# A change to a kernel

A Trainium2 kernel in raw Bass. Each change is traced through the code before it is run; then its result is given, and at the end why.

## The inputs

From the reference program:

~~~python
D_MODEL = 1024
BATCH = 1
SEQ = 512
DEPTH = 2
DEC_BATCH = 8
DEC_SEQ = 8
PAST_LEN = 512
PAGE_SIZE = 128
N_A_LAYERS = DEPTH // 2
N_B_LAYERS = DEPTH - N_A_LAYERS
HGRN_EXPAND = 128
H_A = D_MODEL // HGRN_EXPAND
DK_A = HGRN_EXPAND
DV_A = D_MODEL // H_A
CHUNK_A = 64
H_B = 16
HD_B = D_MODEL // H_B
Q_BLOCK = 128
D_FF = 4 * D_MODEL
EPS = 1e-6
SB_BIAS_INIT = -6.0
kernel_name = 'yoco_hgrn2_stickbreaking_decoder_step'
_drawn_inputs = setup_inputs
def setup_inputs(seed: int = 0) -> dict:
    key = jax.random.key(seed)
    ks = jax.random.split(key, 24)
    f32 = jnp.float32
    n_pages = PAST_LEN // PAGE_SIZE
    n_used = DEC_BATCH * n_pages
    n_pool = n_used + max(n_used // 4, 1)
    nrm = jax.random.normal
    page_table = jax.random.permutation(ks[0], n_pool)[:n_used].reshape(DEC_BATCH, n_pages).astype(jnp.int32)
    return {
        'x_prompt': nrm(ks[1], (BATCH, SEQ, D_MODEL), f32),
        'x_sample': nrm(ks[2], (DEC_BATCH, DEC_SEQ, D_MODEL), f32),
        'state_hgrn': 0.5 * nrm(ks[3], (N_A_LAYERS, DEC_BATCH, H_A, DK_A, DV_A), f32),
        'cache_k': nrm(ks[4], (n_pool, PAGE_SIZE, H_B, HD_B), f32),
        'cache_v': nrm(ks[5], (n_pool, PAGE_SIZE, H_B, HD_B), f32),
        'page_table': page_table,
        'lb_logits': 0.5 * nrm(ks[6], (N_A_LAYERS + 1, D_MODEL), f32),
        'w_in_a': nrm(ks[7], (N_A_LAYERS, D_MODEL, 4 * D_MODEL), f32) * D_MODEL ** -0.5,
        'g_onorm_a': 1.0 + 0.02 * nrm(ks[8], (N_A_LAYERS, D_MODEL), f32),
        'w_out_a': nrm(ks[9], (N_A_LAYERS, D_MODEL, D_MODEL), f32) * D_MODEL ** -0.5,
        'w_kv': nrm(ks[10], (D_MODEL, 2 * D_MODEL), f32) * D_MODEL ** -0.5,
        'g_kv': 1.0 + 0.02 * nrm(ks[11], (D_MODEL,), f32),
        'w_q_b': nrm(ks[12], (N_B_LAYERS, D_MODEL, D_MODEL), f32) * D_MODEL ** -0.5,
        'w_out_b': nrm(ks[13], (N_B_LAYERS, D_MODEL, D_MODEL), f32) * D_MODEL ** -0.5,
        'sb_bias': SB_BIAS_INIT + 0.1 * nrm(ks[19], (N_B_LAYERS, H_B), f32),
        'w_up': nrm(ks[14], (DEPTH, D_MODEL, D_FF), f32) * D_MODEL ** -0.5,
        'w_down': nrm(ks[15], (DEPTH, D_FF, D_MODEL), f32) * D_FF ** -0.5,
        'g_mix': 1.0 + 0.02 * nrm(ks[16], (DEPTH, D_MODEL), f32),
        'g_mlp': 1.0 + 0.02 * nrm(ks[17], (DEPTH, D_MODEL), f32),
        'g_final': 1.0 + 0.02 * nrm(ks[18], (D_MODEL,), f32),
    }
def setup_inputs(seed=0):
    import zlib
    import numpy as np
    out = dict(_drawn_inputs(seed))
    spreads = {}
    factors = {'g_onorm_a': 15.601,
     'g_kv': 21.85,
     'sb_bias': 64.0,
     'g_final': 24.414,
     'g_mlp': 4.853,
     'w_q_b': 8.0,
     'w_out_b': 8.0}
    for name, (base, spread) in spreads.items():
        noise = np.random.default_rng([zlib.crc32(name.encode()), seed]).standard_normal(out[name].shape)
        drawn = base * np.exp(spread * noise) if base else spread * noise
        out[name] = __import__('jax').numpy.asarray(drawn.astype(out[name].dtype))
    for name, factor in factors.items():
        out[name] = (out[name] * factor).astype(out[name].dtype)
    return out
~~~

## The kernel

This version passes the check below. Parts that the changes do not touch are left out, as marked.

~~~python
from contextlib import ExitStack
import concourse.bass as bass
from concourse import mybir
from concourse.alu_op_type import AluOpType as ALU
ACT = mybir.ActivationFunctionType
F32 = mybir.dt.float32
F32R = mybir.dt.float32r
U32 = mybir.dt.uint32
I32 = mybir.dt.int32
P = 128
DM = 1024
NB = DM // P
SEQ = 512
NSEQ = 8
NEW = 8
SMP = NSEQ * NEW
T = SEQ + SMP
HALF = T // 2
CH = 128
NCH = SEQ // CH
# ... lines 21 to 27 left out
CLAMP = -43.0
NEG = -1e30
SCALE = HD ** -0.5
LEVELS = [1, 2, 4, 8, 16, 32, 64]
N_LV = len(LEVELS)
SMP_LEVELS = 3
BK = 32
NQ = P // BK
SMALL = [m for m in LEVELS if m < BK]
N_SM = len(SMALL)
LB0, LB1, GON, GKV, GMIX0, GMIX1, GMLP0, GMLP1, GFIN = range(0, 72, 8)
class Count:
    def __init__(self, sem, base=0, i=0, per=0):
        self.sem, self.base, self.i, self.per, self.k = sem, base, i, per, 0
# ... lines 42 to 49 left out
def yoco_step(nc, x_prompt, x_sample, state_hgrn, cache_k, cache_v, page_table, lb_logits, w_in_a,
# ... lines 51 to 53 left out
    with ctx:
# ... lines 55 to 65 left out
        def arena(start, items):
            out = []
            for name, shape, dt in items:
                t, start = sb_at(name, shape, dt, start)
                out.append(t)
            return out
        ident = sb("ident", [P, P])
        ones = sb("ones", [P, P])
        ones_r = sb("ones_r", [P, P], F32R)
        tri_r = sb("tri_r", [P, P], F32R)
        ident_r = sb("ident_r", [P, P], F32R)
        gT = sb("gT", [P, 72])
# ... lines 78 to 80 left out
        eps_t = sb("eps_t", [P, 1])
# ... lines 82 to 84 left out
        neg_r = sb("neg_r", [P, P], F32R)
# ... lines 86 to 92 left out
        rstd = sb("rstd", [P, T])
        hT = sb("hT", [P, NB, T])
        wraw0, whi0, wlo0 = sb("wraw0", [P, 8, 256]), sb("whi0", [P, 8, 256], F32R), sb("wlo0", [P, 8, 256], F32R)
        slot1_at = top[0]
        wraw1, whi1, wlo1 = sb("wraw1", [P, 8, 256]), sb("whi1", [P, 8, 256], F32R), sb("wlo1", [P, 8, 256], F32R)
        wraw, whi, wlo = [wraw0, wraw1], [whi0, whi1], [wlo0, wlo1]
        xa_at = top[0]
        xa_hi = sb("xa_hi", [P, NB, T], F32R)
        xa_lo = sb("xa_lo", [P, NB, T], F32R)
        xb_at = top[0]
# ... lines 103 to 110 stand in the diff
        ar1 = ar + 4 * (N_SM + 1) * BK + 64
        (clf, qq, clo, t1, t2, tq, to, vT, oh, K0, K1, Q0, Q1, Fg, sgg, S, Amat, Ac, As, VK, Vblk, St0, Sn,
         *tot) = arena(
            ar1, [(n, [P, T], F32) for n in ["clf", "qq", "clo", "t1", "t2", "tq", "to", "vT", "oh", "K0",
# ... lines 115 to 122 stand in the diff
        UOFF = {3: 0, 2: 128, 1: 384, 0: 768}
        qT_at = (limit - NB * T * 4) // 64 * 64
        (qT,) = arena(qT_at, [("qT", [P, NB, T], F32)])
        attn_o = qT
        (kf, vf, khi, klo, qhi, qlo, kr, vr, uh0, ul0, ul1, Am0, tl0, tl1, tl2, tl3) = arena(
# ... lines 128 to 146 left out
        acc = [ps(f"acc{s}", [P, 2, 512]) for s in range(2)]
        pL = ps("pL", [P, 2, 512])
        pM = ps("pM", [P, 512])
        pO = ps("pO", [P, 512])
        TB, ZB = acc[1][:, 0, :], acc[1][:, 1, :]
        def sem(name):
            return ctx.enter_context(nc.semaphore(name))
        raw_landed = [sem(f"raw_landed{s}") for s in range(2)]
        hi_done = sem("hi_done")
        lo_done = sem("lo_done")
        unit_done = sem("unit_done")
        acc_free = [sem(f"acc_free{a}") for a in range(2)]
# ... lines 159 to 165 stand in the diff
        act_const = sem("act_const")
        vec_T = sem("vec_T")
        lbs = sem("lbs")
        lbs_act = sem("lbs_act")
        xT_full = sem("xT_full")
        xT_read = sem("xT_read")
        n_sq, n_tot, n_sum, n_rs, n_xf, n_hi = (sem(n) for n in ("n_sq", "n_tot", "n_sum", "n_rs", "n_xf", "n_hi"))
# ... lines 173 to 179 left out
        s0_landed, state_stored = sem("s0_landed"), sem("state_stored")
# ... lines 181 to 184 left out
        tri_done = sem("tri_done")
# ... lines 186 to 201 left out
        block = ctx.enter_context(nc.Block())
        U_IN, U_OUT, U_MLP0 = 0, 4 * NB, 5 * NB
        U_Q = U_MLP0 + 2 * FCH * NB
# ... lines 205 to 219 stand in the diff
        w_q_v = w_q_b.rearrange("l (k p) n -> p (l k) n", p=P)
        w_ob_v = w_out_b.rearrange("l (k p) n -> p (l k) n", p=P)
        w_up_v = [w_up[n].rearrange("(k p) n -> p k n", p=P) for n in range(2)]
# ... lines 223 to 226 left out
        def accv(a):
            return acc[a][:, :, 0:HALF]
        def t2v(t):
            return t[:].rearrange(tok2, a=2)
# ... lines 231 to 234 left out
        def _(sp):
            def panel(s, Pn, halves, first=False):
                if not first:
                    sp.wait_ge(lo_done, Pn - 1)
                for dst, src in halves:
                    sp.dma_start(dst, src).then_inc(raw_landed[s], 16)
            def plain(s, w, col):
                return [(wraw[s][:, 4 * q:4 * q + 4, :], w(q)[:, :, bass.ds(col, 256)]) for q in range(2)]
            def w_in_halves(s, h):
                parts = [(1, 0), (2, 3)][s]
                return [(wraw[s][:, :, n * P:(n + 1) * P], w_in_v[:, :, part, bass.ts(h, P)])
                        for n, part in enumerate(parts)]
            def square(Pb, w):
# ... lines 248 to 255 stand in the diff
            square(U_OUT // 2, lambda q: w_out_v[:, 4 * q:4 * q + 4, :])
            def mlp(n, Ub):
                with sp.Fori(0, FCH) as c:
                    with sp.Fori(0, 2) as i:
# ... lines 260 to 334 left out
            for n in range(SEQ // P + 1):
# ... lines 336 to 338 left out
                else:
                    sp.dma_start(y_sample.rearrange("s n d -> (s n) d"), yrow[n % 2][0:SMP, :]).then_inc(y_stored[n % 2], 16)
            sp.wait_ge(y_stored[0], 48)
            sp.wait_ge(y_stored[1], 32)
            sp.wait_ge(kv_stored, 64 * NPAIR)
            sp.wait_ge(state_stored, 32 * NB)
        @block.gpsimd
        def _(pool):
            chain = Count(pool_chain)
            def link(ins):
                pool.wait_ge(pool_chain, chain.inc(ins))
            link(pool.memset(ident[:], 0.0))
            link(pool.affine_select(out=ident[:], in_=ident[:], compare_op=ALU.not_equal, fill=1.0, base=0,
                                    pattern=[[-1, P]], channel_multiplier=1))
            pool.memset(ones[:], 1.0).then_inc(pool_const, 1)
# ... lines 354 to 366 stand in the diff
                link(pool.tensor_copy(masks[rows, N_SM, :], ident[rows, rows]))
            for n in range(2):
                rows = slice(BK * n, BK * n + BK)
                v = seqmask[rows]
                link(pool.memset(v, 1.0))
# ... lines 372 to 375 left out
            for t, w, n in ((row_head, NEW, H_B), (row_pair, 2 * NEW, NPAIR)):
                link(pool.memset(t[:], 1.0))
                link(pool.affine_select(out=t[:], in_=t[:], compare_op=ALU.is_ge, fill=0.0, base=0,
# ... lines 379 to 384 stand in the diff
            link(pool.memset(neg_f[:], 0.0))
            link(pool.affine_select(out=neg_f[:], in_=neg_f[:], compare_op=ALU.is_ge, fill=NEG, base=-1,
                                    pattern=[[1, P]], channel_multiplier=-1))
            link(pool.memset(neg_s[:], 0.0))
            link(pool.affine_select(out=neg_s[:], in_=neg_s[:], compare_op=ALU.is_ge, fill=NEG, base=-1,
                                    pattern=[[1, SMP]], channel_multiplier=-1))
            v = neg_s[:].rearrange("p (s n) -> p s n", n=NEW)
            pool.affine_select(out=v, in_=v, compare_op=ALU.is_ge, fill=NEG, base=0,
                               pattern=[[-NEW, NSEQ], [0, NEW]], channel_multiplier=1).then_inc(pool_const, 1)
# ... lines 394 to 405 stand in the diff
                    pool.wait_ge(kv_hi, 2 * j + a + 1)
                    for k in range(0, 8, 4):
                        ins = pool.tensor_tensor(wlo0[:, k:k + 4, cols], wraw0[:, k:k + 4, cols],
                                                 whi0[:, k:k + 4, cols].bitcast(F32), ALU.subtract)
                    ins.then_inc(kv_lo, 1)
            split_low(U_OB // 2, U_END // 2)
        @block.scalar
        def _(act):
            act.preload_act_table_set("natural_log_exp_and_others")
            def wsplit(s, Pn, n_use, first=False):
                act.wait_ge(raw_landed[s], 32 * n_use)
                if not first:
                    act.wait_ge(unit_done, 2 * Pn - 2)
                act.activation(whi[s][:], wraw[s][:], ACT.Copy).then_inc(hi_done, 1)
            act.dma_start(vec_rows[0:16, :], lb_logits.rearrange("a (m p) -> (a m) p", p=P)).then_inc(vec_landed, 16)
            for r, v in ((GON, g_onorm_a), (GMIX0, g_mix), (GMLP0, g_mlp)):
                n = v.shape[0] * NB
                act.dma_start(vec_rows[r:r + n, :], v.rearrange("a (m p) -> (a m) p", p=P)).then_inc(vec_landed, 16)
# ... lines 424 to 442 stand in the diff
                    act.activation(nrm[:, m, :], hT[:, m, :], ACT.Square).then_inc(n_sq, 1)
            def norm_rstd(call):
                act.wait_ge(n_sum, call + 1)
                act.activation(rstd[:].rearrange(tok2, a=2), pL[:, :, 0:HALF], ACT.Ln, scale=1.0 / DM,
# ... lines 447 to 459 stand in the diff
                    act.activation(dst[:, m, :], hT[:, m, :], ACT.Copy, scale=gT[:, g + m:g + m + 1]).then_inc(n_hi, 1)
                    act.activation(nrm[:, m, :], hT[:, m, :], ACT.Square).then_inc(n_sq, 1)
            def h_block(U):
                return lambda m: act.wait_ge(acc_free[m % 2], (U + m) // 2 + 2)
            def last_and_norm(Pd, Ub, call, app, g):
# ... lines 465 to 468 left out
                scaled_blocks(h_block(Ub), call, app, g, xa_hi, 0, 3)
                panel_split(3)
                scaled_blocks(h_block(Ub), call, app, g, xa_hi, 3, 5)
                panel_split(4)
# ... lines 473 to 503 stand in the diff
                act.wait_ge(unit_done, 4 * h + 3)
                act.activation(t2v(vT), accv(0), ACT.Copy).then_inc(acc_free[0], 1)
            def values_T(p):
# ... lines 507 to 509 left out
            def small_blocks(p):
                act.wait_ge(L_free[0], 7 * p + 4)
                for i in range(NQ):
                    rows = slice(BK * i, BK * i + BK)
                    act.activation(Amat[rows, :, rows], Ac[rows, 0:NCH, :], ACT.Copy).then_inc(a_blocks, 1)
                for i in range(2):
                    rows = slice(BK * i, BK * i + BK)
                    act.activation(As[rows, rows], Ac[rows, NCH, :], ACT.Copy).then_inc(a_blocks, 1)
            def level_32(p):
                act.wait_ge(L_full, 14 * p + 8)
                for i in (0, 2):
                    rows = slice(BK * i, BK * i + BK)
# ... lines 522 to 540 left out
            def out_rstd(q):
# ... lines 542 to 545 left out
                act.activation(rstd[:, SEQ:T], pM[:, SMP:2 * SMP], ACT.Ln, scale=1.0 / P,
                               bias=eps_t[:, 0:1]).then_inc(o_rs, 1)
# ... lines 548 to 557 left out
            def head(h, par, products, finish):
                p, q = h - 1, h - 2
                if finish:
                    out_rstd(q)
                if products:
                    values_T(p)
                    wsplit(1, 2 * h + 1, h + 1)
                    gate_og(p)
                if finish:
                    out_hi(q)
                    act.dma_start(St0[:], state_hgrn[0][:, bass.ds(p, 1)].rearrange("s a k v -> k (s a) v")
                                  ).then_inc(s0_landed, 16)
                if par is not None:
                    gate_f(h)
                    wsplit(0, 2 * h + 2, h + 2)
                    gate_q(h)
                if products:
                    small_blocks(p)
                    level_32(p)
                    level_64(p)
                    keys_T(p)
                if par is not None:
# ... lines 580 to 587 stand in the diff
            head(NB, None, True, True)
            out_rstd(NB - 1)
            out_hi(NB - 1)
            last_and_norm(U_OUT // 2, U_OUT, n_norm["mlp0"], n_app["mlp0"], GMLP0)
            def mlp(Ub, Hb, Xh):
                def hidden(c):
                    with act.Fori(0, 2) as i:
                        for s in range(2):
                            for a in range(2):
                                n = Hb + NB * c + 4 * i + 2 * s + a
                                act.wait_ge(acc_free[a], Ub // 2 + 8 * c + 2 * i + s + 2)
                                act.wait_ge(x_ready, Xh + NB * c + 4 * i + 2 * s + a - 1)
                                act.activation(sqr_t[a][:], relu_t[a][:], ACT.Square).then_inc(sqr_done, 1)
# ... lines 601 to 638 left out
            def q_new_rows(j):
# ... lines 640 to 642 left out
                for hh in range(2):
                    rows = slice(64 * hh, 64 * hh + 64)
# ... lines 645 to 753 left out
            for n in range(SEQ // P + 1):
# ... lines 755 to 760 left out
                act.activation(yrow[n % 2][0:w, 0:512], pL[0:w, 0, :], ACT.Copy).then_inc(y_read, 1)
        @block.vector
        def _(dve):
            def lo_part(dst, hi, full, sem_hi, count):
                dve.wait_ge(sem_hi, count)
                dve.tensor_tensor(dst, full, hi.bitcast(F32), ALU.subtract).then_inc(x_ready, 1)
# ... lines 767 to 783 stand in the diff
            dve.reciprocal(small[:, NB:2 * NB], small[:, 0:NB]).then_inc(lbs, 1)
            dve.wait_ge(lbs, 5)
            dve.tensor_tensor(small[:, 2 * NB:3 * NB], small[:, 2 * NB:3 * NB], small[:, NB:2 * NB], ALU.mult).then_inc(lbs, 1)
# ... lines 787 to 811 stand in the diff
            def forget_mid(h):
                dve.wait_ge(fz_act, 4 * h + 2)
                dve.wait_ge(acc_free[0], 2 * h + 2)
                dve.tensor_tensor(t2[:], clf[:], t1[:], ALU.add).then_inc(fz_dve, 1)
                dve.wait_ge(fz_act, 4 * h + 3)
                dve.tensor_scalar(Fg[:], Fg[:], omlb[:, bass.ds(h, 1)], lb[:, bass.ds(h, 1)], ALU.mult, ALU.add
                                  ).then_inc(fz_dve, 1)
            def forget_keys(h, par):
                dve.wait_ge(fz_act, 4 * h + 4)
                dve.tensor_scalar(K[par][:], t2[:], omlb[:, bass.ds(h, 1)], None, ALU.mult).then_inc(fz_dve, 1)
            def query_in(h):
                dve.wait_ge(unit_done, 4 * h + 2)
                dve.tensor_scalar(t2v(qq), accv(1), CLAMP, None, ALU.max).then_inc(acc_free[1], 1)
            def query_out(h, par):
                dve.wait_ge(q_act, 3 * h + 3)
                dve.wait_ge(acc_free[1], 2 * h + 2)
                dve.tensor_tensor(qq[:], qq[:], tq[:], ALU.mult).then_inc(q_dve, 1)
                dve.wait_ge(q_dve, 2 * h + 1)
                dve.wait_ge(fz_dve, 3 * h + 2)
                dve.tensor_tensor(Q[par][:], qq[:], Fg[:], ALU.mult).then_inc(q_dve, 1)
# ... lines 832 to 878 left out
            def states(p):
                dve.wait_ge(lev_up, 21 * p + 21)
                dve.wait_ge(L_full, 14 * p + 11)
                for n in range(NCH):
                    kv = pL[:, 0, n * P:(n + 1) * P]
# ... lines 884 to 887 left out
                    ins = dve.scalar_tensor_tensor(out=S[:, n, :], in0=S[:, n - 1, :], scalar=tot[-1][:, n:n + 1], in1=kv,
                                                   op0=ALU.mult, op1=ALU.add)
                    ins.then_inc(s_chain if n < NCH - 1 else L_free[0], 1)
            def sample_states(p):
                dve.wait_ge(sn_scaled, p + 1)
                for n in range(2):
                    dve.wait_ge(L_full, 14 * p + 12 + n)
                    dve.tensor_tensor(Sn[:, 4 * n:4 * n + 4, :], Sn[:, 4 * n:4 * n + 4, :],
                                      pL[:, 1 - n, :].rearrange("p (s v) -> p s v", v=P), ALU.add).then_inc(L_free[1 - n], 1)
            def out_norm(q):
                dve.wait_ge(o_rs, 2 * q + 2)
                dve.tensor_tensor(oh[:, 0:SEQ], pO[:], rstd[:, 0:SEQ], ALU.mult).then_inc(o_norm, 1)
                dve.tensor_tensor(oh[:, SEQ:T], pM[:, 0:SMP], rstd[:, SEQ:T], ALU.mult).then_inc(M_free, 1)
# ... lines 901 to 903 left out
                dve.tensor_tensor(oh[:], oh[:], sgg[:], ALU.mult).then_inc(o_out, 1)
            def out_lo(q):
                lo_part(xb_lo[:, bass.ds(q, 1), :].rearrange("p a t -> p (a t)"),
                        xb_hi[:, bass.ds(q, 1), :].rearrange("p a t -> p (a t)"), oh[:], ho_hi, q + 1)
# ... lines 908 to 914 stand in the diff
                if products:
                    level_into_A(p, 1)
                    fold(p, pp, 0)
                    level_into_A(p, 2)
                    gate_out(p)
                if finish:
                    out_lo(q)
                if products:
                    fold(p, pp, 1)
                if par is not None:
                    forget_in(h)
                if products:
                    level_into_A(p, 3)
                    fold(p, pp, 2)
                    level_into_A(p, 4)
                if par is not None:
                    forget_mid(h)
                if products:
                    fold(p, pp, 3)
                    level_into_A(p, 5)
                if par is not None:
                    forget_keys(h, par)
                if products:
                    fold(p, pp, 4)
                if par is not None:
                    query_in(h)
                if products:
                    level_into_A(p, 6)
                    fold(p, pp, 5)
                    fold(p, pp, 6)
                    sample_decay(p, finish)
                if par is not None:
                    query_out(h, par)
                if products:
# ... lines 949 to 957 stand in the diff
                head(2 * i + 1, 1, True, True)
            head(NB, None, True, True)
            out_norm(NB - 1)
            out_lo(NB - 1)
            def add_to_h(Ub):
                with dve.Fori(0, 4) as i:
                    for a in range(2):
# ... lines 965 to 974 stand in the diff
                    dve.wait_ge(unit_done, Ub + m + 1)
                    dve.tensor_tensor(hv, hv, accv(m % 2), ALU.add).then_inc(acc_free[m % 2], 1)
                    if m and g is not None:
                        scaled_low(app, g, m - 1, xa_hi, xa_lo)
# ... lines 979 to 1020 left out
            def queries(s):
                wait(dve, zS_full, 2 * s)
                for hh in range(2):
                    rows = slice(64 * hh, 64 * hh + 64)
# ... lines 1025 to 1251 left out
        def _(pe):
            def unit(s, a, Pn, x_hi, x_lo, Xb):
                unit_part(s, a, Pn, x_hi, x_lo, Xb, 0, 8)
            def unit_part(s, a, Pn, x_hi, x_lo, Xb, k0, k1):
# ... lines 1256 to 1264 left out
                if k1 == 8:
                    last.then_inc(unit_done, 1)
            def panel(s, Pn, x_hi, x_lo, Xb):
                pe.wait_ge(lo_done, Pn + 1)
                for a in range(2):
                    unit(s, a, Pn, x_hi, x_lo, Xb)
            def square(Ub, x_hi, x_lo, Xb):
                with pe.Fori(0, 2) as i:
# ... lines 1273 to 1300 stand in the diff
                if not isinstance(p, int) or 7 * p + n // 2:
                    pe.wait_ge(L_free[n % 2], 7 * p + n // 2)
            def values_T(p):
                bank_free(0, p)
                pe.wait_ge(acc_free[0], 2 * p + 3)
# ... lines 1306 to 1350 left out
            def sample_states(p):
# ... lines 1352 to 1354 left out
                for n in range(2):
                    rows = slice(BK * n, BK * n + BK)
# ... lines 1357 to 1399 left out
            def projections(h):
                def fill(n0, n1):
                    for n in range(n0, n1):
                        (s, a), k = divmod(n // 8, 2), n % 8
                        if (a, k) == (0, 0):
# ... lines 1405 to 1412 stand in the diff
                head_products(2 * i, 0, projections(2 * i + 1), HEAD_AT)
            OUT_ORDER = [(a, k) for a in range(2) for k in range(NB - 2)] + [(0, NB - 2), (1, NB - 2)]
            def out_fill(n0, n1):
                for n in range(n0, n1):
                    a, k = OUT_ORDER[n]
                    if n == 0:
                        pe.wait_ge(lo_done, U_OUT // 2 + 1)
# ... lines 1420 to 1665 left out
~~~

## The check

Each version is built for the chip and then run in the instruction-level simulator with its race detector on. The run must end, and the outputs must be finite and agree with the reference within bounds. A version can fail by a data race, a semaphore race, a deadlock, NaN or inf, wrong values, a read of memory that it has not written, or a refusal by the build. The simulator fills memory that was never written with NaN and refuses most reads of bytes that still belong to an earlier tile.

## Change 1, to the kernel above

~~~diff
--- before.py
+++ after.py
@@ -103,8 +103,6 @@
         xb_hi = sb("xb_hi", [P, NB, T], F32R)
         xb_lo = sb("xb_lo", [P, NB, T], F32R)
         ar = top[0]
-        tri_f, neg_f, wide = arena(xb_at + NB * T * 4 + T * 4, [("tri_f", [P, P], F32), ("neg_f", [P, P], F32),
-                                                                ("wide", [P, N_SM, P], F32)])
         x_rows, xs_rows = arena(xb_at, [("x_rows", [P, SEQ // P, DM], F32), ("xs_rows", [SMP, DM], F32)])
         vec_rows, bias_row = arena(xa_at, [("vec_rows", [72, P], F32), ("bias_row", [1, H_B], F32)])
         masks, seqmask = arena(ar, [("masks", [P, N_SM + 1, BK], F32), ("seqmask", [SMP, NSEQ // 2], F32)])
@@ -115,8 +113,13 @@
                                              "K1", "Q0", "Q1", "Fg", "sgg"]]
             + [("S", [P, NCH, P], F32), ("Amat", [P, NCH, P], F32), ("Ac", [P, NCH + 1, BK], F32), ("As", [SMP, SMP], F32), ("VK", [P, 2, 5, P], F32),
                ("Vblk", [SMP, NSEQ // 2, P], F32), ("St0", [P, NSEQ, P], F32), ("Sn", [P, NSEQ, P], F32)]
-            + [(f"tot{2 * m}", [P, (T if m < 8 else SEQ) // (2 * m)], F32) for m in LEVELS])
+            + [(f"tot{2 * m}", [P, (T if m < 8 else SEQ) // (2 * m)], F32) for m in LEVELS]
+            + [("tri_f", [P, P], F32), ("neg_f", [P, P], F32), ("wide", [P, N_SM, P], F32),
+               ("diag", [P, NCH + 1, P], F32), ("x_ss", [P, NCH + 1], F32), ("x_rs", [P, NCH + 1], F32)])
+        tot, (tri_f, neg_f, wide, diag, x_ss, x_rs) = tot[:N_LV], tot[N_LV:]
         K, Q = [K0, K1], [Q0, Q1]
+        xn = [oh, K1, Q1, sgg]
+        (x_sq,) = arena(ar1, [("x_sq", [P, DM], F32)])
         TOT_S = tot[SMP_LEVELS - 1][:, SEQ // NEW:T // NEW]
         GROUPS = [[(3, 0), (2, 128)], [(1, 0)], [(0, 0)]]
         GCOL, GW = [0, 384, 768], [384, 384, 512]
@@ -159,7 +162,10 @@
         x_ready = sem("x_ready")
         vec_landed = sem("vec_landed")
         bias_landed = sem("bias_landed")
-        x_landed = sem("x_landed")
+        x_landed = [sem(f"x_landed{c}") for c in range(NCH + 1)]
+        f_landed, first_hi, first_lo = sem("f_landed"), sem("first_hi"), sem("first_lo")
+        x_ss_done, x_rs_done, diag_done, rs0_full, rs0_read, clamped = (sem(n) for n in (
+            "x_ss_done", "x_rs_done", "diag_done", "rs0_full", "rs0_read", "clamped"))
         pool_const = sem("pool_const")
         pool_chain = sem("pool_chain")
         dve_const = sem("dve_const")
@@ -205,15 +211,15 @@
         U_OB = U_Q + NB
         U_MLP1 = U_OB + NB
         U_END = U_MLP1 + 2 * FCH * NB
-        X_N0, X_HG, X_N1 = 0, NB, 2 * NB
-        X_HID0 = 3 * NB
+        X_F, X_N0, X_HG, X_N1 = 0, NB, 2 * NB, 3 * NB
+        X_HID0 = 4 * NB
         X_Q = X_HID0 + FCH * NB
         X_KV = X_Q + NB
         X_OB = X_KV + NB
         X_N3 = X_OB + NB
         X_HID1 = X_N3 + NB
-        n_norm = {"mix0": 0, "mlp0": 1, "mix1": 2, "mlp1": 3, "final": 4}
-        n_app = {"mix0": 0, "mlp0": 1, "q": 2, "kv": 3, "mlp1": 4, "final": 5}
+        n_norm = {"mlp0": 0, "mix1": 1, "mlp1": 2, "final": 3}
+        n_app = {"first": 0, "mix0": 1, "mlp0": 2, "q": 3, "kv": 4, "mlp1": 5}
         w_in_v = w_in_a.rearrange("l (k p) (g n) -> p (l k) g n", p=P, g=4)
         w_out_v = w_out_a.rearrange("l (k p) n -> p (l k) n", p=P)
         w_kv_v = w_kv.rearrange("(k p) (g n) -> p k g n", p=P, g=2)
@@ -248,8 +254,15 @@
                 with sp.Fori(0, 2) as i:
                     for s in range(2):
                         panel(s, Pb + 2 * i + s, plain(s, w, 512 * i + 256 * s))
-            for s in range(2):
-                panel(s, s, w_in_halves(s, 0), first=True)
+            def x_chunk(c):
+                sp.dma_start(x_rows[:, c, :], x_prompt[0, c * P:(c + 1) * P, :]).then_inc(x_landed[c], 16)
+            sp.dma_start(xs_rows[:], x_sample.rearrange("s n d -> (s n) d")).then_inc(x_landed[NCH], 16)
+            x_chunk(0)
+            sp.dma_start(wraw0[:, :, 0:P], w_in_v[:, :, 1, 0:P]).then_inc(f_landed, 16)
+            for c in range(1, NCH):
+                x_chunk(c)
+            panel(0, 0, [(wraw0[:, 4 * q:4 * q + 4, P:2 * P], w_in_v[:, 4 * q:4 * q + 4, 0, 0:P]) for q in range(2)], first=True)
+            panel(1, 1, w_in_halves(1, 0), first=True)
             with sp.Fori(1, NB) as h:
                 for s in range(2):
                     panel(s, 2 * h + s, w_in_halves(s, h))
@@ -354,13 +367,27 @@
             link(pool.memset(wide[:], 0.0))
             for n, m in enumerate(SMALL):
                 link(pool.memset(wide[:, n, :].rearrange("p (b j) -> p b j", j=2 * m)[:, :, m:2 * m], 1.0))
-            for n, m in enumerate(SMALL):
+            def level_mask(n, m):
                 nb = P // (2 * m)
                 v = wide[:, n, :].rearrange("p (b j) -> p b j", j=2 * m)
                 link(pool.affine_select(out=v, in_=v, compare_op=ALU.is_ge, fill=0.0, base=0,
                                         pattern=[[-2 * m, nb], [0, 2 * m]], channel_multiplier=1))
                 link(pool.affine_select(out=v, in_=v, compare_op=ALU.is_ge, fill=0.0, base=m - 1,
                                         pattern=[[2 * m, nb], [0, 2 * m]], channel_multiplier=-1))
+            level_mask(0, SMALL[0])
+            pool.wait_ge(first_hi, 1)
+            for k in range(0, 8, 2):
+                ins = pool.tensor_tensor(wlo0[:, k:k + 2, 0:P], wraw0[:, k:k + 2, 0:P], whi0[:, k:k + 2, 0:P].bitcast(F32),
+                                         ALU.subtract)
+            ins.then_inc(first_lo, 1)
+            pool.wait_ge(raw_landed[0], 32)
+            link(pool.tensor_copy(whi0[:, :, P:2 * P], wraw0[:, :, P:2 * P]))
+            for k in range(0, 8, 2):
+                ins = pool.tensor_tensor(wlo0[:, k:k + 2, P:2 * P], wraw0[:, k:k + 2, P:2 * P],
+                                         whi0[:, k:k + 2, P:2 * P].bitcast(F32), ALU.subtract)
+            ins.then_inc(lo_done, 1)
+            for n in range(1, N_SM):
+                level_mask(n, SMALL[n])
             for i in range(NQ):
                 rows = slice(BK * i, BK * i + BK)
                 link(pool.tensor_copy(masks[rows, 0:N_SM, :], wide[rows, :, rows]))
@@ -379,6 +406,13 @@
                                         pattern=[[-w, n]], channel_multiplier=1))
                 link(pool.affine_select(out=t[:], in_=t[:], compare_op=ALU.is_ge, fill=0.0, base=w - 1,
                                         pattern=[[w, n]], channel_multiplier=-1))
+            def split_low_panel(s, Pn):
+                pool.wait_ge(hi_done, Pn)
+                for k in range(0, 8, 2):
+                    ins = pool.tensor_tensor(wlo[s][:, k:k + 2, :], wraw[s][:, k:k + 2, :],
+                                             whi[s][:, k:k + 2, :].bitcast(F32), ALU.subtract)
+                ins.then_inc(lo_done, 1)
+            split_low_panel(1, 1)
             link(pool.memset(tri_f[:], 1.0))
             link(pool.affine_select(out=tri_f[:], in_=tri_f[:], compare_op=ALU.is_ge, fill=0.0, base=0,
                                     pattern=[[-1, P]], channel_multiplier=1))
@@ -394,12 +428,8 @@
             def split_low(P0, P1):
                 with pool.Fori(P0 // 2, P1 // 2) as i:
                     for s in range(2):
-                        pool.wait_ge(hi_done, 2 * i + s + 1)
-                        for k in range(0, 8, 2):
-                            ins = pool.tensor_tensor(wlo[s][:, k:k + 2, :], wraw[s][:, k:k + 2, :],
-                                                     whi[s][:, k:k + 2, :].bitcast(F32), ALU.subtract)
-                        ins.then_inc(lo_done, 1)
-            split_low(0, U_OB // 2)
+                        split_low_panel(s, 2 * i + s)
+            split_low(2, U_OB // 2)
             with pool.Fori(0, NPAIR) as j:
                 for a in range(2):
                     cols = slice(a * P, (a + 1) * P)
@@ -424,19 +454,30 @@
             for r, v in ((GKV, g_kv), (GFIN, g_final)):
                 act.dma_start(vec_rows[r:r + NB, :], v.rearrange("(m p) -> m p", p=P)).then_inc(vec_landed, 16)
             act.dma_start(bias_row[:], sb_bias).then_inc(bias_landed, 16)
-            act.dma_start(x_rows[:], x_prompt.rearrange("a (c p) d -> p (a c) d", p=P)).then_inc(x_landed, 16)
-            act.dma_start(xs_rows[:], x_sample.rearrange("s n d -> (s n) d")).then_inc(x_landed, 16)
-            act.dma_start(St0[:], state_hgrn[0, :, 0].rearrange("s k v -> k s v")).then_inc(s0_landed, 16)
-            for s in range(2):
-                wsplit(s, s, 1, first=True)
-            act.wait_ge(pool_const, 1)
-            act.activation(ones_r[:], ones[:], ACT.Copy).then_inc(act_const, 1)
-            act.activation(ident_r[:], ident[:], ACT.Copy).then_inc(act_const, 1)
+            def x_squares(c):
+                w = P if c < NCH else SMP
+                rows = x_rows[:, c, :] if c < NCH else xs_rows[:]
+                act.wait_ge(x_landed[c], 16)
+                act.activation(x_sq[0:w, :], rows, ACT.Square, accum_out=x_ss[0:w, c:c + 1]).then_inc(x_ss_done, 1)
+            act.wait_ge(dve_const, 1)
+            x_squares(NCH)
+            x_squares(0)
+            act.wait_ge(f_landed, 16)
+            act.activation(whi0[:, :, 0:P], wraw0[:, :, 0:P], ACT.Copy).then_inc(first_hi, 1)
+            for c in range(1, NCH):
+                x_squares(c)
+            act.wait_ge(dve_const, 3)
+            for m in range(NB):
+                act.wait_ge(xT_read, 2 * NCH if m < 4 else 2 * NCH + 1)
+                act.activation(xb_hi[:, m, :], hT[:, m, :], ACT.Copy, scale=gT[:, GMIX0 + m:GMIX0 + m + 1]).then_inc(n_hi, 1)
+            act.wait_ge(x_ss_done, NCH + 1)
+            act.activation(x_rs[:], x_ss[:], ACT.Ln, scale=1.0 / DM, bias=eps_t[:, 0:1]).then_inc(x_rs_done, 1)
+            act.wait_ge(x_rs_done, 1)
+            act.activation(x_rs[:], x_rs[:], ACT.Exp, scale=-0.5).then_inc(x_rs_done, 1)
             act.wait_ge(lbs, 3)
             act.activation(small[:, 2 * NB:4 * NB], small[:, 0:2 * NB], ACT.Exp).then_inc(lbs_act, 1)
-            for m in range(NB):
-                act.wait_ge(xT_full, m + 1)
-                act.activation(hT[:, m, 0:SEQ], pL[:, m % 2, :], ACT.Copy).then_inc(xT_read, 1)
+            wsplit(1, 1, 1, first=True)
+            act.dma_start(St0[:], state_hgrn[0, :, 0].rearrange("s k v -> k s v")).then_inc(s0_landed, 16)
             def squares(ready, m0=0, m1=NB):
                 for m in range(m0, m1):
                     ready(m)
@@ -447,13 +488,6 @@
                                bias=eps_t[:, 0:1]).then_inc(n_rs, 1)
                 act.wait_ge(n_rs, 2 * call + 1)
                 act.activation(rstd[:], rstd[:], ACT.Exp, scale=-0.5).then_inc(n_rs, 1)
-            def norm_hi(app, dst):
-                for m in range(NB):
-                    act.wait_ge(n_xf, NB * app + m + 1)
-                    act.activation(dst[:, m, :], nrm[:, m, :], ACT.Copy).then_inc(n_hi, 1)
-            def x_block(m):
-                act.wait_ge(xT_read, NB)
-                act.wait_ge(dve_const, 4)
             def scaled_blocks(ready, call, app, g, dst, m0, m1):
                 for m in range(m0, m1):
                     ready(m)
@@ -473,31 +507,25 @@
                 scaled_blocks(h_block(Ub), call, app, g, xa_hi, 5, NB)
                 panel_split(5)
                 norm_rstd(call)
-            squares(x_block)
-            norm_rstd(0)
-            norm_hi(0, xa_hi)
-            act.wait_ge(pool_const, 2)
-            act.activation(tri_r[:], tri_f[:], ACT.Copy).then_inc(tri_done, 1)
-            act.activation(neg_r[:], neg_f[:], ACT.Copy).then_inc(tri_done, 1)
             def log_chain(src, dst, c, want):
                 act.wait_ge(*want)
                 act.wait_ge(c.sem, c.inc(act.activation(dst[:], src[:], ACT.Exp, scale=-1.0)))
                 act.wait_ge(c.sem, c.inc(act.activation(dst[:], dst[:], ACT.Ln, bias=1.0)))
             def gate_f(h):
                 c = Count(fz_act, 0, h, 4)
-                log_chain(clf, t1, c, (acc_free[0], 2 * h + 2))
+                log_chain(clf, t1, c, (clamped, 1) if isinstance(h, int) and h == 0 else (acc_free[0], 2 * h + 2))
                 c.inc(act.activation(Fg[:], t1[:], ACT.Exp, scale=-1.0))
                 act.wait_ge(fz_dve, 3 * h + 1)
                 c.inc(act.activation(t2[:], t2[:], ACT.Exp, scale=-1.0))
                 c.end()
             def gate_q(h):
                 c = Count(q_act, 0, h, 3)
-                log_chain(qq, tq, c, (acc_free[1], 2 * h + 2))
+                log_chain(qq, tq, c, (clamped, 2) if isinstance(h, int) and h == 0 else (acc_free[1], 2 * h + 2))
                 c.inc(act.activation(tq[:], tq[:], ACT.Exp, scale=-1.0))
                 c.end()
             def gate_og(h):
                 c = Count(og_act, 0, h, 3)
-                log_chain(clo, to, c, (acc_free[1], 2 * h + 3))
+                log_chain(clo, to, c, (clamped, 3) if isinstance(h, int) and h == 0 else (acc_free[1], 2 * h + 3))
                 c.inc(act.activation(to[:], to[:], ACT.Exp, scale=-1.0))
                 c.end()
             def values(h):
@@ -580,8 +608,21 @@
                     values(h)
                 if products:
                     out_squares(p)
-            head(0, 0, False, False)
+            def xa_blocks(m0, m1):
+                for m in range(m0, m1):
+                    act.wait_ge(n_xf, m + 1)
+                    act.activation(xa_hi[:, m, :], xn[m % 4][:], ACT.Copy).then_inc(n_hi, 1)
+            gate_f(0)
+            xa_blocks(0, 4)
+            wsplit(0, 2, 2)
+            gate_q(0)
+            xa_blocks(4, NB)
+            act.activation(ones_r[:], ones[:], ACT.Copy).then_inc(act_const, 1)
+            act.activation(ident_r[:], ident[:], ACT.Copy).then_inc(act_const, 1)
             head(1, 1, True, False)
+            act.wait_ge(pool_const, 2)
+            act.activation(tri_r[:], tri_f[:], ACT.Copy).then_inc(tri_done, 1)
+            act.activation(neg_r[:], neg_f[:], ACT.Copy).then_inc(tri_done, 1)
             with act.Fori(1, NB // 2) as i:
                 head(2 * i, 0, True, True)
                 head(2 * i + 1, 1, True, True)
@@ -767,17 +808,39 @@
             for n in range(2):
                 dve.memset(start_mark[0:1, n:n + 1], 0.0).then_inc(sqr_done, 1)
             dve.memset(eps_t[:], EPS).then_inc(acc_free[0], 1)
+            dve.memset(x_ss[:], 1.0).then_inc(dve_const, 1)
             dve.memset(Amat[:], 0.0).then_inc(acc_free[1], 1)
             dve.memset(Ac[:], 0.0)
-            dve.memset(As[:], 0.0).then_inc(dve_const, 1)
+            dve.memset(As[:], 0.0)
+            dve.wait_ge(xT_full, 1)
+            dve.tensor_copy(hT[:, :, SEQ:T], pM[:].rearrange("p (m t) -> p m t", t=SMP)).then_inc(xT_read, 1)
+            def x_block(c, b):
+                bank = (pL, acc[1])[c % 2]
+                dve.wait_ge(xT_full, 2 * c + b + 2)
+                dve.tensor_copy(hT[:, 4 * b:4 * b + 4, c * P:(c + 1) * P], bank[:, b, :].rearrange("p (m t) -> p m t", t=P)
+                                ).then_inc(xT_read, 1)
+            for c in range(NCH - 1):
+                for b in range(2):
+                    x_block(c, b)
             dve.wait_ge(vec_T, 1)
             dve.tensor_copy(gT[:], pO[:, 0:72]).then_inc(dve_const, 1)
             dve.tensor_copy(bias_h[:], pO[:, 72:72 + H_B]).then_inc(dve_const, 1)
-            dve.wait_ge(dve_const, 2)
+            dve.wait_ge(dve_const, 3)
             dve.tensor_tensor(small[:, 2 * NB:3 * NB], gT[:, LB0:LB0 + NB], gT[:, LB1:LB1 + NB], ALU.max).then_inc(lbs, 1)
             dve.wait_ge(lbs, 1)
             dve.tensor_tensor(small[:, 0:NB], gT[:, LB0:LB0 + NB], small[:, 2 * NB:3 * NB], ALU.subtract).then_inc(lbs, 1)
             dve.tensor_tensor(small[:, NB:2 * NB], gT[:, LB1:LB1 + NB], small[:, 2 * NB:3 * NB], ALU.subtract).then_inc(lbs, 1)
+            for b in range(2):
+                x_block(NCH - 1, b)
+            def scaled_low(app, g, m, hi, lo):
+                dve.wait_ge(n_hi, NB * app + m + 1)
+                dve.scalar_tensor_tensor(out=lo[:, m, :], in0=hT[:, m, :], scalar=gT[:, g + m:g + m + 1],
+                                         in1=hi[:, m, :].bitcast(F32), op0=ALU.mult, op1=ALU.subtract).then_inc(x_ready, 1)
+            for m in range(NB):
+                scaled_low(n_app["first"], GMIX0, m, xb_hi, xb_lo)
+            dve.wait_ge(x_rs_done, 2)
+            for c in range(NCH + 1):
+                dve.tensor_scalar(diag[:, c, :], ident[:], x_rs[:, c:c + 1], None, ALU.mult).then_inc(diag_done, 1)
             dve.wait_ge(lbs_act, 1)
             dve.tensor_tensor(small[:, 0:NB], small[:, 2 * NB:3 * NB], small[:, 3 * NB:4 * NB], ALU.add).then_inc(lbs, 1)
             dve.wait_ge(lbs, 4)
@@ -787,25 +850,20 @@
             dve.tensor_tensor(omlb[:], small[:, 3 * NB:4 * NB], small[:, NB:2 * NB], ALU.mult).then_inc(lbs, 1)
             dve.wait_ge(lbs, 6)
             dve.tensor_scalar(lb[:], small[:, 2 * NB:3 * NB], 2.0 ** -60, None, ALU.max).then_inc(lbs, 1)
-            dve.wait_ge(xT_full, NB + 1)
-            dve.tensor_copy(hT[:, :, SEQ:T], pM[:].rearrange("p (m t) -> p m t", t=SMP)).then_inc(dve_const, 1)
-            def norm_apply(call, app, g, hi, lo):
-                dve.wait_ge(n_rs, 2 * call + 2)
-                for m in range(NB + 2):
-                    if m < NB:
-                        dve.scalar_tensor_tensor(out=nrm[:, m, :], in0=hT[:, m, :], scalar=gT[:, g + m:g + m + 1],
-                                                 in1=rstd[:], op0=ALU.mult, op1=ALU.mult).then_inc(n_xf, 1)
-                    if m >= 2:
-                        dve.wait_ge(n_xf, NB * app + m - 1)
-                        lo_part(lo[:, m - 2, :], hi[:, m - 2, :], nrm[:, m - 2, :], n_hi, NB * app + m - 1)
             def add_square(call, m):
                 dve.wait_ge(n_sq, NB * call + m + 1)
                 if m > 1:
                     dve.wait_ge(n_tot, (NB - 1) * call + m - 1)
                 dve.tensor_tensor(nrm[:, 0, :], nrm[:, 0, :], nrm[:, m, :], ALU.add).then_inc(n_tot, 1)
-            for m in range(1, NB):
-                add_square(0, m)
-            norm_apply(n_norm["mix0"], n_app["mix0"], GMIX0, xa_hi, xa_lo)
+            def first_gate(dst, a, n, unit):
+                dve.wait_ge(unit_done, unit)
+                dve.tensor_tensor(t2v(dst), accv(a), t2v(rstd), ALU.mult).then_inc(acc_free[a], 1)
+                dve.wait_ge(acc_free[a], (unit - 1) // 2 + 2)
+                dve.tensor_scalar(dst[:], dst[:], CLAMP, None, ALU.max).then_inc(clamped, 1)
+                dve.wait_ge(clamped, n)
+            def first_values():
+                dve.wait_ge(unit_done, 3)
+                dve.tensor_tensor(t2v(vT), accv(0), t2v(rstd), ALU.mult).then_inc(acc_free[0], 1)
             def forget_in(h):
                 dve.wait_ge(unit_done, 4 * h + 1)
                 dve.tensor_scalar(t2v(clf), accv(0), CLAMP, None, ALU.max).then_inc(acc_free[0], 1)
@@ -908,7 +966,9 @@
             def head(h, par, products, finish):
                 p, q = h - 1, h - 2
                 pp = (h + 1) % 2 if par is None else 1 - par
-                if products:
+                if products and isinstance(p, int) and p == 0:
+                    first_gate(clo, 1, 3, 4)
+                elif products:
                     gate_in(p)
                 if finish:
                     out_norm(q)
@@ -949,9 +1009,38 @@
                     sample_values(p)
                     states(p)
                     sample_states(p)
+            def xa_scaled(m):
+                if m >= 4:
+                    dve.wait_ge(n_hi, NB * n_app["mix0"] + m - 3)
+                dve.scalar_tensor_tensor(out=xn[m % 4][:], in0=hT[:, m, :], scalar=gT[:, GMIX0 + m:GMIX0 + m + 1],
+                                         in1=rstd[:], op0=ALU.mult, op1=ALU.mult).then_inc(n_xf, 1)
+            def xa_low(m):
+                dve.wait_ge(n_xf, m + 1)
+                lo_part(xa_lo[:, m, :], xa_hi[:, m, :], xn[m % 4][:], n_hi, NB * n_app["mix0"] + m + 1)
+            dve.wait_ge(rs0_full, 1)
+            dve.tensor_copy(rstd[:, 0:SEQ], pL[:, 0, :]).then_inc(rs0_read, 1)
+            dve.tensor_copy(rstd[:, SEQ:T], pL[:, 1, 0:SMP]).then_inc(rs0_read, 1)
+            dve.wait_ge(rs0_read, 2)
+            first_gate(clf, 0, 1, 1)
+            for m in range(4):
+                xa_scaled(m)
+            dve.wait_ge(lbs, 8)
+            forget_mid(0)
+            xa_low(0)
+            forget_keys(0, 0)
+            xa_low(1)
+            first_gate(qq, 1, 2, 2)
+            for m in range(4, 6):
+                xa_scaled(m)
+                xa_low(m - 2)
+            query_out(0, 0)
+            first_values()
+            for m in range(6, NB):
+                xa_scaled(m)
+                xa_low(m - 2)
+            xa_low(NB - 2)
+            xa_low(NB - 1)
             dve.wait_ge(pool_const, 2)
-            dve.wait_ge(lbs, 8)
-            head(0, 0, False, False)
             head(1, 1, True, False)
             with dve.Fori(1, NB // 2) as i:
                 head(2 * i, 0, True, True)
@@ -965,10 +1054,6 @@
                         hv = hT[:, bass.ds(2 * i + a, 1), :].rearrange("p o (a b) -> p (o a) b", a=2)
                         dve.wait_ge(unit_done, Ub + 2 * i + a + 1)
                         dve.tensor_tensor(hv, hv, accv(a), ALU.add).then_inc(acc_free[a], 1)
-            def scaled_low(app, g, m, hi, lo):
-                dve.wait_ge(n_hi, NB * app + m + 1)
-                dve.scalar_tensor_tensor(out=lo[:, m, :], in0=hT[:, m, :], scalar=gT[:, g + m:g + m + 1],
-                                         in1=hi[:, m, :].bitcast(F32), op0=ALU.mult, op1=ALU.subtract).then_inc(x_ready, 1)
             def add_to_h_last(Ub, call, app=None, g=None):
                 for m in range(NB):
                     hv = hT[:, m, :].rearrange(tok2, a=2)
@@ -1273,28 +1358,33 @@
                     for s in range(2):
                         panel(s, Ub // 2 + 2 * i + s, x_hi, x_lo, Xb)
             pe.wait_ge(pool_const, 1)
+            pe.wait_ge(x_landed[NCH], 16)
+            for m in range(NB):
+                last = pe.transpose(pM[:, m * SMP:(m + 1) * SMP], xs_rows[:, m * P:(m + 1) * P], ident[0:SMP, 0:SMP])
+            last.then_inc(xT_full, 1)
+            def x_transposed(c):
+                bank = (pL, acc[1])[c % 2]
+                pe.wait_ge(x_landed[c], 16)
+                for b in range(2):
+                    if c > 1:
+                        pe.wait_ge(xT_read, 2 * (c - 2) + b + 2)
+                    for m in range(4):
+                        last = pe.transpose(bank[:, b, m * P:(m + 1) * P], x_rows[:, c, (4 * b + m) * P:(4 * b + m + 1) * P],
+                                            ident[:])
+                    last.then_inc(xT_full, 1)
+            for c in range(NCH - 1):
+                x_transposed(c)
             pe.wait_ge(vec_landed, 96)
             pe.transpose(pO[:, 0:72], vec_rows[:], ident[0:72, 0:72])
             pe.wait_ge(bias_landed, 16)
             pe.matmul(pO[:, 72:72 + H_B], ones[0:1, :], bias_row[:], start=True, stop=True).then_inc(vec_T, 1)
-            pe.wait_ge(x_landed, 32)
-            for m in range(NB):
-                if m >= 2:
-                    pe.wait_ge(xT_read, m - 1)
-                for c in range(NCH):
-                    last = pe.transpose(pL[:, m % 2, c * P:(c + 1) * P], x_rows[:, c, m * P:(m + 1) * P], ident[:])
-                last.then_inc(xT_full, 1)
-            for m in range(NB):
-                last = pe.transpose(pM[:, m * SMP:(m + 1) * SMP], xs_rows[:, m * P:(m + 1) * P], ident[0:SMP, 0:SMP])
-            last.then_inc(xT_full, 1)
+            x_transposed(NCH - 1)
             def norm_sum(call):
                 pe.wait_ge(n_tot, (NB - 1) * (call + 1))
                 for hf in range(2):
                     last = pe.matmul(pL[:, hf, 0:HALF], ones[:], nrm[:, 0, hf * HALF:(hf + 1) * HALF],
                                      start=True, stop=True)
                 last.then_inc(n_sum, 1)
-            pe.wait_ge(xT_read, NB)
-            norm_sum(0)
             def chunks(t, c):
                 return t[:, c * CH:(c + 1) * CH]
             def bank_free(n, p):
@@ -1405,8 +1495,21 @@
                             pe.wait_ge(lo_done, 2 * h + s + 1)
                         unit_part(s, a, 2 * h + s, xa_hi, xa_lo, X_N0, k, k + 1)
                 return fill
+            def first_unit(s, a, ready, need):
+                pe.wait_ge(ready, need)
+                unit(s, a, s, xb_hi, xb_lo, X_F)
+            def first_rstd():
+                pe.wait_ge(diag_done, NCH + 1)
+                pe.wait_ge(xT_read, 2 * NCH + 1)
+                for c in range(NCH):
+                    pe.matmul(pL[:, 0, c * P:(c + 1) * P], ones[:], diag[:, c, :], start=True, stop=True)
+                pe.matmul(pL[:, 1, 0:SMP], ones[0:SMP, :], diag[0:SMP, NCH, 0:SMP], start=True, stop=True).then_inc(rs0_full, 1)
             HEAD_AT = [0, 3, 5, 8, 11, 14, 16, 19, 21, 24, 26, 27, 28, 30, 32]
-            projections(0)(0, 32)
+            first_unit(0, 0, first_lo, 1)
+            first_rstd()
+            first_unit(0, 1, lo_done, 1)
+            for a in range(2):
+                first_unit(1, a, lo_done, 2)
             head_products(0, 0, projections(1), HEAD_AT)
             with pe.Fori(1, NB // 2) as i:
                 head_products(2 * i - 1, 1, projections(2 * i), HEAD_AT)
~~~

### Trace

1. Hunks, in order.
 - Tiles: `tri_f, neg_f, wide` leave xb and join the end of the `ar1` arena, with `diag`, `x_ss`, `x_rs`. `xn` aliases oh, K1, Q1, sgg; `x_sq` aliases the arena's head.
 - Semaphores: `x_landed` becomes five, and nine others are new.
 - Counts: X_F is added, the X_ bases shift by NB, `n_norm` loses mix0, and `n_app` gains "first" and loses "final".
 - SP: x arrives in chunks, and panel 0 in two parts.
 - Pool: panel 0's low parts and second high part; `split_low` waits `Pn`, not `Pn + 1`.
 - ACT: squares by row, xb_hi, x_rs; the mix0 norm is removed; head 0 is unrolled; tri_r comes later.
 - DVE: hT copies, diag, first gates, xa.
 - PE: chunked transposes into pL and acc[1], first units, first_rstd.

2. Space. The fifteen [P, T] tiles take 34560 bytes; S through Sn 20352; tot about 2336; the additions 512+512+2560+2560+64+64 = 6272. That makes 63520. Printed tiles below are about 146976 (six weight tiles 49152, xa and xb 73728, hT 18432, rstd 2304, constants about 3360), and masks with seqmask take 832. The sum is about 211328 against the about 208 KiB that the Trainium skill's SBUF page gives as usable. Lines 78 to 92 are partly left out. The visible small constants (small, omlb, lb, eps_t, neg_s, row_head, row_pair) need under 1 KiB. It fits on what is printed, narrowly; the rest cannot be formed.

3. Is `tot[-1]` broken by the longer list? `tot, (...) = tot[:N_LV], tot[N_LV:]` leaves seven levels and unpacks exactly six. Sound.

4. x_rows covers xb bytes 0 to 16384 and xs_rows 16384 to 20480; xb_hi block m starts at 2304m. Does ACT overwrite rows that PE still reads? For m < 4 it waits xT_read 8: samples 1, chunks 0 to 2 six, chunk 3 b=0 one. Blocks 0 to 3 end at 9216, inside chunk 2, whose transposes precede in PE order. Chunk 3's b=1 half, at 14336 on, is untouched. Blocks 4 to 7 wait 9, after every transpose. ACT's own row squares come earlier on its queue. xb_lo, which meets the tail of xs_rows, waits n_hi. Ordered.

5. Transposes. xT_full goes 1 for samples, then 2c+b+2, matching x_block. Chunk 2 b=0 reuses pL after xT_read 2 (samples, c0 b0); chunk 3 b=0 reuses acc[1] bank 0 after 4 (samples, c0 twice, c1 b0). DVE stops for vec_T between chunks 2 and 3, and PE produces vec_T before `x_transposed(NCH - 1)`, needing only 4 and 5. No cycle. acc[1] is next written by first_unit(0,1), after first_rstd's `xT_read` 9; first_unit(0,0) uses acc[0].

6. x_sq covers 4096 bytes, so clf and qq (4608). Can DVE write clf while ACT still squares? first_gate(clf) follows rs0_full, which needs diag_done 5, then x_rs_done 2, then `x_ss_done, NCH + 1`. Closed. Successive x_sq writes stay on ACT, which the skill's ScalarE description calls strict FIFO, and nobody reads x_sq.

7. x_ss[64:128, 4] is not written by the sample squares. `dve.memset(x_ss[:], 1.0)` fills it and ACT waits dve_const 1. Hence Ln, Exp and diag are finite. The sample matmul uses only `diag[0:SMP, NCH, 0:SMP]`. ones.T @ diag puts x_rs[t] in every row, which is rstd broadcast; each start=True clears bits, not the columns finished earlier.

8. Removed waits. dve_const ends at 3, and the printed waits ask at most 3. ACT reads ones and ident without its old pool_const wait, but it has passed xT_read, from DVE, from PE, which waited pool_const 1. DVE reads ident for diag behind xT_full the same way. eps_t's memset precedes the dve_const increments in DVE order. Amat, Ac and As are covered by dve_const 3.

9. Panel counts. hi_done no longer counts panel 0: wsplit(1,1) makes 1, wsplit(0,2,2) makes 2, and `pool.wait_ge(hi_done, Pn)` matches. lo_done counts panel 0 once, after its second half, then panel 1 makes 2; `split_low(2, ...)` starts at i=1. SP refills wraw0 after lo_done 1, which follows first_hi, first_lo and Pool's own reads. Pool's `raw_landed[0]` 32 needs both DMAs fully; panel 2 cannot add before lo_done 1. The columns suit: part 1 in 0:P, part 0 in P:2P. Pool's whi0 copy is linked before its subtraction and has disjoint columns from what PE reads.

10. Gates at the first head. clf: unit_done 1, acc_free[0] 1 to 2, clamped 1. qq: unit_done 2, acc_free[1] to 2, clamped 2. Values: unit_done 3, acc_free[0] to 3, which `values_T` expects as 2p+3. clo: unit_done 4, acc_free[1] to 3, clamped 3. The ACT gates wait clamped, not acc_free, so the unclamped store is not read. For h=1, acc_free[0] 4 is as before.

11. Deadlock trial. ACT gate_f(0) waits clamped 1, then fz_dve 1; DVE has issued four xa_scaled without waits and passes lbs 8 from its own chain. forget_mid's second half waits fz_act 3, which ACT gives before waiting fz_dve. ACT xa_blocks(0,4) consume n_xf 1 to 4. DVE takes n_hi 9 and 10, then qq at unit_done 2. ACT wsplit(0,2,2) needs unit_done 2 and raw_landed 64, both free of DVE's later work. gate_q follows clamped 2; DVE's low 2 and 3 need n_hi 11 and 12, given before gate_q. xa_low(4) needs n_hi 13, after gate_q, whose input DVE has already given. It drains.

12. xn reuse: xa_scaled(4) writes xn[0] after n_hi 9 and after xa_low(0), which DVE's wait for acc_free[1] 2 in first_gate(qq) covers; at m=6, n_hi 11 and xa_low(2), and at m=7, n_hi 12 and xa_low(3), both covered by DVE's wait for q_dve 1 in query_out. K1, Q1, sgg and oh are next written in head(1) or later, behind xa_low(7). xa_hi over vec_rows follows vec_T through DVE.

13. Could PE overwrite pL before the rstd copies, as bank_free skips the first use of each bank at p=0? DVE frees acc_free[0] to 2 and 3 only after `rs0_read` 2, and values_T waits 3. Any earlier bank 1 write would need K0 or Q0, also later on DVE.

14. Shifts: x_ready gets eight for X_F, eight for X_N0, in DVE order. norm_apply waited `NB * app` on n_xf, which only mix0 could satisfy, so "final" and norm_apply look dead elsewhere; those lines are left out. tri_r comes after head(1); its users' waits are left out, and tri_f has its own bytes in the `ar1` arena.

15. Weighing: no printed line fails. The riskiest new access is xb_hi over x_rows, closed by the xT_read 8 and 9 waits. Residual risks are the narrow space sum and unseen users of tri_r. The forecast is a pass.

Verdict before the run: it passes the check (chance of passing: 79 in 100).

### Result

The version failed with a data race.

~~~text
RaceCondition: Single-core race (core 0)
WRITE(x_sq_124) without proper synchronization with prior op WRITE(x_sq_124) which is Activation instruction #8, but this WRITE is only synchronized with Activation instructions through #0.
Prior Instruction I-1415 : ACT Activation wait:S[x_landed4]>=16 out=[dt.float32@x_sq_124_set:[[1024, 64], [1, 1024]], dt.float32@x_ss_122_set+4:[[5, 64], [1, 1]]] in=[dt.float32@xs_rows_83_set:[[1024, 64], [1, 1024]], 0, 1, 0] func=ActivationFunctionType.Square  update:S[x_ss_done]++1
Current Instruction I-1417 : ACT Activation wait:S[x_landed0]>=16 out=[dt.float32@x_sq_124_set:[[1024, 128], [1, 1024]], dt.float32@x_ss_122_set:[[5, 128], [1, 1]]] in=[dt.float32@x_rows_82_set:[[4096, 128], [1, 1024]], 0, 1, 0] func=ActivationFunctionType.Square  update:S[x_ss_done]++1
~~~

## Trying a fix

The message names two writes of `x_sq`, both on ACT: I-1415 is `x_squares(NCH)` (64 partitions, `x_landed4`), and I-1417 is `x_squares(0)` (128 partitions, `x_landed0`). The second is synchronized with ACT only through #0, while the first is #8. The change's `x_squares` waits only for its input DMA and sends every square to the one scratch tile. Step 6 relied on queue order and on the absence of readers, but unordered completions still conflict. Chunks 1 to 3 repeat the slip. The last square's read of chunk 3 also precedes `xb_hi` blocks 5 to 7 on the same bytes, with the `x_ss_done` wait only afterwards. A repair can await each square's completion. Call order is NCH, 0, 1, 2, 3, giving counts 1 to 5; a wait after each square covers both places without more space.

~~~diff
--- before.py
+++ after.py
@@ -460,4 +460,5 @@
                 act.wait_ge(x_landed[c], 16)
                 act.activation(x_sq[0:w, :], rows, ACT.Square, accum_out=x_ss[0:w, c:c + 1]).then_inc(x_ss_done, 1)
+                act.wait_ge(x_ss_done, (c + 1) % (NCH + 1) + 1)
             act.wait_ge(dve_const, 1)
             x_squares(NCH)
~~~

Each square now finishes before ACT issues the next write of `x_sq`, and the fifth before `xb_hi` overwrites `x_rows`. The counts 1, 2, 3, 4, 5 follow the call order, and each awaited increment comes from an instruction already issued, so no cycle is added. No bytes or increments change. The remaining risk is a second fault behind this early stop, in the left-out users of `tri_r` or of the shifted counts; a pass is more likely. Chance of passing: 76 in 100.

The patched version passed the check.

The run confirms that the reported fault is gone and that nothing behind it fails the check; the patched version was not run on a chip. The wait cures the reported race: it orders the writes of `x_sq`. It gives up any overlap between successive squares and holds the `whi0` split until square 0 is done. Whether the `x_rows` reads needed cover before `xb_hi` was not tested alone. No other printed place needs mending.

## Why change 1 failed

The rule comes from the message: on ACT, a write over an earlier write needs that write's completion awaited, by ACT itself or through another engine, or an explicit drain between the two, even when ACT issues both. Before the change, `squares` stored each block in its own `nrm[:, m, :]`, so successive squares in one pass shared no bytes and no such wait was needed.

For the reported pair only the checker objects. No printed line reads `x_sq`, the sums go to separate `x_ss` columns, and the printed first reuse, `first_gate(clf, 0, 1, 1)`, comes through `x_ss_done` 5. The order of those dead stores therefore cannot change a result on a chip.

The trace in hindsight. Step 6 reached the exact access and closed it wrongly: "Successive x_sq writes stay on ACT, which the skill's ScalarE description calls strict FIFO, and nobody reads x_sq." That answers whether values suffer, not whether the writes are ordered for the race detector. FIFO order was taken to mean that one store completes before the next begins, though the Trainium skill's VectorE page warns that same-engine order does not make a read-after-write safe.

The printed lines sufficed: one buffer, five calls, and only `act.wait_ge(x_landed[c], 16)` in `x_squares`. The same engine's `act.wait_ge(x_rs_done, 1)` and `log_chain` waits show the kernel synchronizing ACT with itself, there where the second instruction reads the output of the first.

Step 4 made the same move with "ACT's own row squares come earlier on its queue". The `xT_read` waits trace to PE and DVE, not to those ACT reads, so step 15's credit to those waits leaves the ACT reads resting on queue order, which no run tested by itself; the patched version puts `x_ss_done` 5 before `xb_hi`. Step 15's "no printed line fails" was false because of the `x_sq` store in `x_squares`.

To carry over. When a change reuses one scratch output for several instructions on one engine other than TensorE, find a completion wait, on that engine or through another, or an explicit drain, between each overlapping pair of writes, even if the contents are never read. Matmuls of one row tile that accumulate into one output are a different case, since TensorE completes them in program order. Queue order on ACT did not satisfy this race detector.
